# A change to a kernel

A Trainium2 kernel in raw Bass. Each change is traced through the code before it is run; then its result is given, and at the end why.

## The inputs

From the reference program:

~~~python
D_MODEL = 1024
BATCH = 1
SEQ = 512
DEPTH = 1
D_CONV = D_MODEL
CONV_K = 3
HEAD_DIM = 64
N_HEADS = D_MODEL // HEAD_DIM
N_KV_HEADS = 4
GROUP = N_HEADS // N_KV_HEADS
D_ATTN = N_HEADS * HEAD_DIM
D_KV = N_KV_HEADS * HEAD_DIM
WINDOW = 128
BLOCK = 128
ROPE_THETA = 10000.0
D_FF = 2816
N_MOD = 9
EPS = 1e-6
ADA_INIT = 0.5
NEG_INF = -1e30
IN_SPLITS = [D_CONV, D_CONV, D_CONV, D_ATTN, D_KV, D_KV, D_MODEL, D_MODEL]
IN_OFFSETS = [int(o) for o in np.cumsum(IN_SPLITS)[:-1]]
D_IN = int(sum(IN_SPLITS))
MIX_WIDTH = D_MODEL
NSA_WIDTH = MIX_WIDTH // 2
NSA_HEAD_DIM = 64
NSA_HEADS = NSA_WIDTH // NSA_HEAD_DIM
NSA_KV_HEADS = 2
NSA_GROUP = NSA_HEADS // NSA_KV_HEADS
NSA_KV_WIDTH = NSA_KV_HEADS * NSA_HEAD_DIM
CMP_STRIDE = 16
CMP_BLOCK = 2 * CMP_STRIDE
CMP_HIDDEN = 4 * NSA_HEAD_DIM
SEL_BLOCK = 64
N_SELECT = 16
WINDOW_2 = 512
Q_BLOCK = 128
FORCED_SCORE = 1.0e4
MLSTM_WIDTH = MIX_WIDTH - NSA_WIDTH
MLSTM_HEADS = 4
MLSTM_V_DIM = MLSTM_WIDTH // MLSTM_HEADS
def setup_inputs(seed=0):
    out = dict(first_inputs(seed))
    for name, value in second_inputs(seed + 1).items():
        if name != "x":
            out[name + "_2"] = value
    return out
def setup_inputs(seed=0):
    import zlib
    import numpy as np
    out = dict(_drawn_inputs(seed))
    spreads = {}
    factors = {'g_ffn1': 4.738,
     'sinks': 8.0,
     'g_ffn2': 4.909,
     'cmp_pos_k_2': 52.788,
     'cmp_pos_v_2': 7.582,
     'conv_b_2': 6.631,
     'mlstm_norm_2': 3.897,
     'mix_norm_post_2': 3.607,
     'xattn_norm_pre_2': 4.443,
     'mem_norm_2': 2.742,
     'xattn_norm_post_2': 13.285,
     'ffn_norm_pre_2': 11.202,
     'ffn_norm_post_2': 22.535}
    for name, (base, spread) in spreads.items():
        noise = np.random.default_rng([zlib.crc32(name.encode()), seed]).standard_normal(out[name].shape)
        drawn = base * np.exp(spread * noise) if base else spread * noise
        out[name] = __import__('jax').numpy.asarray(drawn.astype(out[name].dtype))
    for name, factor in factors.items():
        out[name] = (out[name] * factor).astype(out[name].dtype)
    return out
~~~

## The kernel

This version passes the check below. Parts that the changes do not touch are left out, as marked.

~~~python
from contextlib import ExitStack
import numpy as np
import concourse.bass as bass
from concourse import mybir
F32 = mybir.dt.float32
F32R = mybir.dt.float32r
ALU = mybir.AluOpType
ACT = mybir.ActivationFunctionType
AX = mybir.AxisListType.X
P = 128
S = 512
D = 1024
DT = D // P
# ... lines 14 to 16 left out
MEM = 256
HD = 64
# ... lines 19 to 21 left out
BLOCK = P * DT * 2 * P
# ... lines 23 to 34 left out
ADA_FIRST = 8
WARM = 3
# ... lines 37 to 57 left out
NDIST = S + P
class Joined:
    def __init__(self, first, second):
        self.first, self.second = first, second
    def __getitem__(self, at):
        rows, t, cut = at
# ... lines 64 to 66 left out
        self.sem, self.names, self.given = sem, names, 0
# ... lines 68 to 74 left out
def build(nc, ten):
    ctx = ExitStack()
    with ctx:
        def sem(name):
            return ctx.enter_context(nc.semaphore(name))
# ... lines 80 to 84 left out
        mods = sb("mods", [P, 72])
        gains = sb("gains", [P, 5, DT])
        negsink = sb("negsink", [P, 16])
        halfnorm = sb("halfnorm", [P, 4])
        c_act = sb("c_act", [P, DT])
        eps, warm = sb("eps", [P, 1]), sb("warm", [P, 1])
# ... lines 91 to 107 left out
        raw = [sb(f"raw{k}", [P, DT, 256]) for k in range(2)]
        w_hi = [sb(f"w_hi{k}", [P, DT, 256], F32R) for k in range(2)]
        with ExitStack() as s:
            ada_slots += [alloc(s, f"ada_slot{b}", [P, 2, D]) for b in (4, 5)]
        w_lo = [sb(f"w_lo{k}", [P, DT, 256], F32R) for k in range(2)]
# ... lines 113 to 121 left out
        square_pair = sb("square", [P, 2, S])
        square = [square_pair[:, k, :] for k in range(2)]
        sumsq = sb("sumsq", [P, S])
# ... lines 125 to 133 left out
        zeros = sb("zeros", [P, 256])
        ones = sb("ones", [P, P])
# ... lines 136 to 138 left out
        ps = ctx.enter_context(nc.psum_tensor("ps", [P, 8, S], F32))
# ... lines 140 to 143 left out
        with ExitStack() as s:
            selector = alloc(s, "selector", [97, NDIST])
            rel = alloc(s, "rel", [97, 8])
            relb = alloc(s, "relb", [97, 8, P])
            biasrow = [alloc(s, f"biasrow{h}", [P, NDIST]) for h in range(8)]
        with ExitStack() as s:
            hid_hi, hid_lo = alloc(s, "hid_hi", [P, 8, S], F32R), alloc(s, "hid_lo", [P, 8, S], F32R)
            y = alloc(s, "y", [P, DT, S])
            with ExitStack() as t:
# ... lines 153 to 155 left out
                ada_acc = [alloc(t, f"ada_acc{k}", [P, D]) for k in range(2)]
# ... lines 157 to 255 left out
        scratch = nc.dram_tensor("bias_rows", (8, P, NDIST), F32, kind="Internal").ap()
# ... lines 257 to 270 left out
        ada_first_in = [sem(f"ada_first_in{b}") for b in range(ADA_FIRST)]
        sel_in, rel_in, mem_in = sem("sel_in"), sem("rel_in"), sem("mem_in")
        raw_in = [sem("raw_in0"), sem("raw_in1")]
        split_hi, split_lo = sem("split_hi"), sem("split_lo")
        block_done, block_used = sem("block_done"), sem("block_used")
        half_done, half_used = sem("half_done"), sem("half_used")
# ... lines 277 to 282 stand in the diff
        sq_ready, sumsq_step = sem("sq_ready"), sem("sumsq_step")
        ms_ready, root_ready = sem("ms_ready"), sem("root_ready")
        rinv_ready, rstd_ready = sem("rinv_ready"), sem("rstd_ready")
        normed_ready, act32_ready, act_ready = sem("normed_ready"), sem("act32_ready"), sem("act_ready")
# ... lines 287 to 295 left out
        relb_ready, brow_sum, brow_copied = sem("relb_ready"), sem("brow_sum"), sem("brow_copied")
# ... lines 297 to 399 left out
        def turned_to(g, rows, width):
# ... lines 401 to 404 left out
            bank = 4 + g % 2 if items[g][0] == "local" else 4
            return ps[0:rows, bank, :].rearrange("p (a n) -> p a n", a=2)[:, :, 0:width]
        HALF = S // 2
# ... lines 408 to 411 left out
        def quad(k, row, column):
            bank = (2 * k, 2 * k + 1, 4 + 2 * k, 5 + 2 * k)[row]
            return ps[:, bank, HALF * column:HALF * column + HALF]
        def quad_row(k, row):
            bank = (2 * k, 2 * k + 1, 4 + 2 * k, 5 + 2 * k)[row]
# ... lines 417 to 443 left out
        def _(sp):
            def load(p, k, stored=None):
                at = 2 * p + k if stored is None else stored
                src = ten["weights"][bass.ds(at * BLOCK, BLOCK)]
                sp.dma_start(raw[k][:].rearrange("p t n -> p (t n)"),
                             src.rearrange("(p n) -> p n", p=P)).then_inc(raw_in[k], 16)
            def next_load(p, k, stored=None):
                sp.wait_ge(split_lo, 2 * p + k - 1)
                load(p, k, stored)
            def load_ada(b, k):
                src = ten["ada"][bass.ds(b * BLOCK, BLOCK)]
                sp.dma_start(ada_raw[k][:].rearrange("p t n -> p (t n)"),
                             src.rearrange("(p n) -> p n", p=P)).then_inc(ada_in[k], 16)
            def next_ada(b, k):
                sp.wait_ge(ada_step, 2 * b - 2)
                load_ada(b, k)
            def load_first(b):
                sp.dma_start(ada_slots[b][:].rearrange("p u n -> p (u n)"),
                             ten["ada"][b * BLOCK:(b + 1) * BLOCK].rearrange("(p n) -> p n", p=P)) \
                    .then_inc(ada_first_in[b], 16)
            for u in range(2):
                sp.dma_start(rel[64 * u:64 * u + 32, :], ten["rel"]).then_inc(rel_in, 16)
            sp.dma_start(selector[64:97, :], ten["selector"]).then_inc(sel_in, 16)
            sp.dma_start(x[:], ten["x"]).then_inc(x_in, 16)
            load_first(0)
            load_first(1)
            sp.dma_start(ident, ten["consts"][:, 0:P]).then_inc(ident_in, 16)
            for b in range(2, ADA_FIRST):
                load_first(b)
            load(0, 0)
            load(0, 1)
            sp.wait_ge(brow_copied, 8)
# ... lines 476 to 481 stand in the diff
            next_ada(ADA_FIRST + 2, 0)
            sp.dma_start(consts[:, P:], ten["consts"][:, P:]).then_inc(consts_in, 16)
            for e, name in enumerate(("w2k", "w2v")):
                sp.dma_start(w2[:, e], ten[name].rearrange("(i p) n -> p i n", p=P)).then_inc(w2_in, 16)
            late = (ADA_BLOCKS - ADA_FIRST) // 2
            with sp.Fori(2, late) as p:
                for k in range(2):
                    next_load(p, k)
                    next_ada(2 * p + k + ADA_FIRST - 1, 1 - k)
# ... lines 491 to 502 left out
            sp.wait_ge(x_kept, 16)
            sp.wait_ge(block_done, done(SEVEN[-1]))
            sp.dma_start(x[:, 0:6, :].rearrange("p t n -> p (t n)"), kept).then_inc(x_back, 16)
            for k in range(2):
                next_load(NB // 2 - 1, k)
            for i, (h, m, n) in enumerate(TAIL_OUT):
                sp.wait_ge(x_ready, 3 * DT + i + 1)
                sp.dma_start(ten["out"][:, m:m + n, token_half(h)],
                             x[:, m:m + n, token_half(h)]).then_inc(y_out, 16)
            sp.wait_ge(y_out, 16 * len(TAIL_OUT))
        @block.tensor
        def _(pe):
            norms, halves = [0], [0]
            def mm(out, lhsT, rhs, start=True, stop=True):
                return nc.tensor.matmul(out, lhsT, rhs, start=start, stop=stop)
            def mm3(out, a_hi, a_lo, b_hi, b_lo, start=True, stop=True):
                mm(out, a_hi, b_hi, start, False)
                mm(out, a_hi, b_lo, False, False)
# ... lines 521 to 531 stand in the diff
                        pe.wait_ge(ready[0], ready[1] + t + 1)
                    for u in range(2):
                        hi, lo = sources[u]
                        cut = slice(u * P, u * P + P)
                        out = ps[:, 2 * k + u, 0:n]
                        mm(out, w_hi[k][:, t, cut], hi[:, t, 0:n], t == 0, False)
                        mm(out, w_hi[k][:, t, cut], lo[:, t, 0:n], False, False)
                        last = mm(out, w_lo[k][:, t, cut], hi[:, t, 0:n], False, t == tiles - 1)
                last.then_inc(block_done, 1)
            def block_by_halves(b, offset):
                k = b % 2
                for t in range(DT):
                    if t == 0:
                        pe.wait_ge(early_lo, 1)
                        pe.wait_ge(block_used, b + 1 - offset)
                    if t == 4:
                        pe.wait_ge(split_lo, b + 1)
# ... lines 549 to 555 left out
            def seven_products(p, k, idx, offset):
# ... lines 557 to 579 left out
                pe.wait_ge(block_used, b + 1 - offset)
# ... lines 581 to 583 left out
                pe.wait_ge(t_low, 4 * idx - 1)
# ... lines 585 to 587 left out
                pe.wait_ge(t_low, 4 * idx)
                product(quad(k, 0, 1), weight(0, up), tokens(0, late)).then_inc(block_done, 1)
            def last_block(b, hi, lo, tiles=DT, offset=0, begin=None):
                k = b % 2
                pe.wait_ge(split_lo, b + 1)
# ... lines 593 to 607 left out
            def block_tm(p, k, hi, lo, tokens=NT, offset=0, between=None):
                b = 2 * p + k
                pe.wait_ge(split_lo, b + 1)
                pe.wait_ge(block_used, b + 1 - offset)
                for i in range(tokens):
                    if between is not None and i == tokens // 2:
                        between()
                    out = ps[:, 2 * k + i // 2, (i % 2) * 256:(i % 2) * 256 + 256]
                    cut = slice(i * P, i * P + P)
                    for t in range(DT):
                        mm(out, hi[:, t, cut], w_hi[k][:, t, :], t == 0, False)
                        mm(out, lo[:, t, cut], w_hi[k][:, t, :], False, False)
                        last = mm(out, hi[:, t, cut], w_lo[k][:, t, :], False, t == DT - 1)
                last.then_inc(block_done, 1)
            def keep_warm(n):
                for _ in range(n):
                    mm(ps[:, 6, 0:P], ones[:], zeros[:, 0:P])
            def stream(n):
                for _ in range(n):
                    mm(ps[:, 6, 0:256], ones[:].bitcast(F32R), zeros[:].bitcast(F32R))
            def add_columns(src, blocks=NT, stop=False):
                for i in range(blocks):
                    last = mm(ps[:, 4, i:i + 1], src[:, i * P:i * P + P], ones[:, 0:1], False,
                              stop and i == blocks - 1)
                return last
            def begin_stats(blocks=NT):
                mm(ps[:, 4, 0:blocks], zeros[:, 0:P], ones[:, 0:blocks], True, False)
                pe.wait_ge(sumsq_step, 5 * (norms[0] + 1))
                add_columns(sumsq, blocks)
            def begin_stats_alone():
                nn = norms[0]
                mm(ps[:, 4, 0:NT], zeros[:, 0:P], ones[:, 0:NT], True, False)
                for t in range(6):
                    pe.wait_ge(sq_ready, DT * nn + t + 1)
                    last = add_columns(square[t % 2] if t else sumsq)
                    if t:
                        last.then_inc(sumsq_step, 1)
            def end_sums(blocks=NT, dense=False):
                nn = norms[0]
                pe.wait_ge(sq_ready, DT * nn + DT - 1)
                add_columns(square[0], blocks)
                stream(6 * dense)
                pe.wait_ge(sq_ready, DT * nn + DT)
                add_columns(square[1], blocks, stop=True).then_inc(ms_ready, 1)
# ... lines 652 to 665 left out
            def begin_two_stats():
                mm(ps[:, 4, 0:2 * NT], zeros[:, 0:P], ones[:, 0:2 * NT], True, False)
                pe.wait_ge(sumsq_step, 5 * (norms[0] + 1))
# ... lines 669 to 691 left out
            def begin_three_stats(part):
# ... lines 693 to 702 left out
                for i in range(NT):
                    at = e * NT + i
                    mm(ps[:, 4, at:at + 1], sums[:, i * P:i * P + P], ones[:, 0:1], False, False)
            def three_stats():
                nn = norms[0]
                for e in range(2):
                    pe.wait_ge(sq_ready, DT * nn + DT - 1 + e)
# ... lines 710 to 712 left out
                    for i in range(NT):
                        at = 2 * NT + i
# ... lines 715 to 726 left out
            def two_blocks(b0, base, offset):
                for t in range(DT + 1):
                    for k, tile in ((0, t), (1, t - 1)):
                        if not 0 <= tile < DT:
                            continue
                        if tile == 0:
                            pe.wait_ge(split_lo, b0 + k + 1)
                            pe.wait_ge(block_used, b0 + k + 1 - offset)
                        pe.wait_ge(act_ready, base + tile + 1)
                        for u in range(2):
                            cut = slice(u * P, u * P + P)
                            out = ps[:, 2 * k + u, :]
                            mm(out, w_hi[k][:, tile, cut], act_hi[:, tile, :], tile == 0, False)
                            mm(out, w_hi[k][:, tile, cut], act_lo[:, tile, :], False, False)
                            last = mm(out, w_lo[k][:, tile, cut], act_hi[:, tile, :], False, tile == DT - 1)
                        if k == 0 and tile == 3:
# ... lines 743 to 754 stand in the diff
                pe.wait_ge(ada_folded, g - 1)
                for c in range(4):
                    last = mm(ps[32 * c:32 * c + 32, 7, g * DT:g * DT + DT], quarter_sum[:],
                              ada_part[g % 2][:, c:32:4])
                last.then_inc(ada_sum, 1)
            def token_tail(b, tiles):
                def products(k, u, h, first=0, end=tiles):
                    cut = slice(u * P, u * P + P)
                    out, tokens = tail_bank(k, u, h), token_half(h)
                    for t in range(first, end):
# ... lines 765 to 768 left out
                def sums(h, src, stop=False):
                    for i in range(2):
                        at = 2 * h + i
# ... lines 772 to 777 left out
                def half_rstd(h):
                    pe.wait_ge(rinv_ready, norms[0] + 1)
                    for i in range(2):
                        at = 2 * h + i
# ... lines 782 to 785 left out
                for k in range(2):
                    pe.wait_ge(split_lo, b + k + 1)
# ... lines 788 to 803 left out
                products(1, 1, 1, tiles - 1).then_inc(tail_done, 1)
# ... lines 805 to 809 left out
            def ffn(idx, b0, act_base, offset=0, begin=None, paired=False, tail=False):
                src = [(act_hi, act_lo)] * 2
                hid = [(hid_hi, hid_lo)] * 2
                ada = idx == 0
                groups = iter([None, *range(2, 9)] if ada else [])
                for third, n in enumerate(THIRDS):
                    s = (b0 + 12 * third) // 2
                    for first, end in gu_loops(n, ada):
                        if paired and third == 0:
                            two_blocks(b0, act_base, offset)
                            block_by_halves(b0 + 2, offset)
                            block_fm(s + 1, 1, src, offset=offset)
                            first = 2
# ... lines 823 to 828 stand in the diff
                                    block_fm(s + i, k, src, (act_ready, act_base), offset=offset)
                        if plain < end:
                            with pe.Fori(plain, end) as i:
                                for k in range(2):
                                    seven_products(s + i, k, idx, offset)
                        g = next(groups, None)
                        if g is not None:
                            ada_folded_columns(g)
                    s += n // 2
                    ready = hid_ready, hid_base(idx, third)
# ... lines 839 to 852 left out
            def attention(g0, g1, fill=None, behind=None, ahead=None):
                def part(r):
# ... lines 855 to 857 left out
                    if c == 0 and u == 0:
                        pe.wait_ge(split_lo, b + 1)
                        if m:
                            pe.wait_ge(block_used, used(b - 1))
                    if c == 0 and u == 1:
                        pe.wait_ge(half_used, halves[0])
# ... lines 864 to 933 left out
                def product(g):
# ... lines 935 to 952 left out
                    tiles = key_tiles(g)
# ... lines 954 to 1021 left out
                for g in range(g0, g1):
# ... lines 1023 to 1027 left out
                    if behind is not None and g >= g1 - 2:
                        behind(g - g1 + 2, 0, 4)
                product(g1 - 1)
            for k in range(START):
                pe.wait_ge(filled, 1)
# ... lines 1033 to 1063 stand in the diff
            with pe.Fori(0, 6) as i:
                for k in range(2):
                    block_fm(AT["conv"] // 2 + i, k, act, (act_ready, 8))
            mix = [(act_hi, act_lo), (hid_hi, hid_lo)]
            with pe.Fori(0, 4) as i:
                for k in range(2):
                    block_fm(AT["zconv"] // 2 + i, k, mix, (hid_ready, FT))
# ... lines 1071 to 1097 left out
            pe.wait_ge(split_lo, AT["misc"] + 1)
# ... lines 1099 to 1315 left out
        def _(act):
            norms = [0]
            count = {"normed": 0, "half": 0}
            def fn(out, in_, func=ACT.Copy, **kw):
                return nc.scalar.activation(out, in_, func, **kw)
# ... lines 1321 to 1334 left out
            def squares(t, src, n=S):
                nn = norms[0]
                if t == 0:
                    if nn:
                        act.wait_ge(ms_ready, nn)
                    fn(sumsq[:, 0:n], src, ACT.Square).then_inc(sq_ready, 1)
                    norms[0] += 1
                    return
                nn -= 1
                if t == DT - 2:
                    fn(warm[:], eps[:, 0:1], ACT.Sqrt)
                if t >= 3 or nn:
                    act.wait_ge(sumsq_step, 5 * nn + max(0, t - 2))
                fn(square[t % 2][:, 0:n], src, ACT.Square).then_inc(sq_ready, 1)
# ... lines 1349 to 1352 left out
            def prenorm(shift=None, first=0, end=DT, after=None, full=None):
                for t in range(first, end):
                    if after is not None and t:
                        after(t - 1)
                    act.wait_ge(normed_ready, count["normed"] + 1)
                    count["normed"] += 1
                    if shift is None:
                        source = gained[t % 4] if full is None else full[:, t, :]
                        fn(act_hi[:, t, :], source).then_inc(act32_ready, 1)
                    else:
                        fn(act_hi[:, t, :], gained[t % 4], ACT.Identity,
                           bias=shift[:, t:t + 1]).then_inc(act32_ready, 1)
# ... lines 1365 to 1544 left out
            def attention(g0, g1, fill=None, ahead=None):
# ... lines 1546 to 1556 left out
                def copy(g):
# ... lines 1558 to 1565 left out
                    rows, width = min(nkeys(g), P), P * len(key_tiles(g))
# ... lines 1567 to 1599 left out
                if items[g0][0] == "sparse":
# ... lines 1601 to 1604 left out
                    for a in range(g0, g1, 3):
# ... lines 1606 to 1634 left out
                        if items[a] == ("sparse", 2, 3, 0):
                            act.wait_ge(block_used, used(AT["mo"] + 1))
                            fn(mo[:], mo[:], ACT.Tanh, scale=0.5).then_inc(ca.sem, ca.one("mo"))
# ... lines 1638 to 1642 left out
                    if g > g0:
                        outs(g - 1)
                outs(g1 - 1)
            act.dma_start(cols[:], ten["cols"]).then_inc(cols_in, 16)
# ... lines 1647 to 1673 stand in the diff
                if t == 0:
                    act.wait_ge(raw_in[1], 16)
                if t < 4:
# ... lines 1677 to 1683 stand in the diff
            prenorm(mods[:, 24:32])
            for i in range(4):
                for u in range(2):
# ... lines 1687 to 1701 left out
            for r in range(5):
# ... lines 1703 to 1709 left out
                fn(unrot[b % 2][:], ps[:, 2 * (b % 2):2 * (b % 2) + 2, :],
                   scale=-HD ** -0.5 if r < 4 else 1.0).then_inc(unrot_ready, 1)
# ... lines 1712 to 1783 left out
            rows = scratch.rearrange("h p n -> h (p n)")[:, P - 1:P - 1 + P * (NDIST - 1)]
# ... lines 1785 to 1883 left out
            for q in range(4):
                hi_next(AT["xq"] + q)
                pair = slice(2 * q, 2 * q + 2)
                fn(mn_hi[:, pair, :], kx[:, pair, :]).then_inc(qk_hi, 1)
                act.wait_ge(block_done, done(AT["xq"] + q))
                fn(qx_hi[:, pair, :], ps[:, 2 * (q % 2):2 * (q % 2) + 2, :],
                   scale=-MEM ** -0.5).then_inc(qk_hi, 1)
# ... lines 1891 to 1895 left out
            fn(root[:, NT:], twosum[:, NT:], ACT.Sqrt, bias=eps[:, 0:1], scale=1.0 / D).then_inc(froot_ready, 1)
            prenorm(full=act_full3)
            act.wait_ge(x_ready, 3 * DT)
            act.dma_start(kept, x[:, 0:6, :].rearrange("p t n -> p (t n)")).then_inc(x_kept, 16)
# ... lines 1900 to 1910 stand in the diff
                if t == 3:
                    pool.wait_ge(split_lo, 1)
                ins = nc.gpsimd.tensor_tensor(w_lo[1][:, pair, :], raw[1][:, pair, :],
                                              w_hi[1][:, pair, :].bitcast(F32), ALU.subtract)
                if t == 3:
                    ins.then_inc(split_lo, 1)
# ... lines 1917 to 1924 left out
            def sum_square(t):
                pool.wait_ge(sq_ready, DT * XPRE_NORM + t + 1)
                if t > 1:
                    pool.wait_ge(sumsq_step, 5 * XPRE_NORM + t - 1)
                nc.gpsimd.tensor_tensor(sumsq[:], sumsq[:], square[t % 2][:], ALU.add).then_inc(sumsq_step, 1)
# ... lines 1930 to 1943 left out
            pool.wait_ge(split_lo, b)
            for t in range(4):
                pair = slice(2 * t, 2 * t + 2)
                ins = nc.gpsimd.tensor_tensor(w_lo[1][:, pair, :], raw[1][:, pair, :],
                                              w_hi[1][:, pair, :].bitcast(F32), ALU.subtract)
            ins.then_inc(split_lo, 1)
        @block.vector
        def _(dve):
# ... lines 1952 to 1975 left out
            def add_squares(t, n=S):
                nn = norms[0]
                if t in (0, DT - 2, DT - 1):
                    return
                dve.wait_ge(sq_ready, DT * nn + t + 1)
                if t > 1:
                    dve.wait_ge(sumsq_step, 5 * nn + t - 1)
                v.tensor_tensor(sumsq[:, 0:n], sumsq[:, 0:n], square[t % 2][:, 0:n],
                                ALU.add).then_inc(sumsq_step, 1)
# ... lines 1985 to 1998 left out
            def prenorm_pair(gain, first):
# ... lines 2000 to 2003 left out
                for t in range(first, first + 2):
                    count["act32"] += 1
                    dve.wait_ge(act32_ready, count["act32"])
                    v.tensor_tensor(act_lo[:, t, :], gained[t % 4], act_hi[:, t, :].bitcast(F32),
                                    ALU.subtract).then_inc(act_ready, 1)
            def prenorm(gain, shift=None, begin=None):
                def low(t):
                    dve.wait_ge(act32_ready, count["act32"] - DT + t + 1)
                    high = act_hi[:, t, :].bitcast(F32)
                    if shift is None:
                        ins = v.tensor_tensor(act_lo[:, t, :], gained[t % 4], high, ALU.subtract)
                    else:
                        ins = v.scalar_tensor_tensor(out=act_lo[:, t, :], in0=gained[t % 4],
                                                     scalar=shift[:, t:t + 1], in1=high,
                                                     op0=ALU.add, op1=ALU.subtract)
# ... lines 2019 to 2029 stand in the diff
                low(DT - 2)
                low(DT - 1)
            def scaled(t, name):
# ... lines 2033 to 2039 left out
            def update_last(b, gate, third):
                k = b % 2
                for u in range(2):
# ... lines 2043 to 2049 left out
                    if gate is not None:
                        ins = v.scalar_tensor_tensor(out=x[:, m, :], in0=sums, scalar=gate[:, m:m + 1],
                                                     in1=x[:, m, :], op0=ALU.mult, op1=ALU.add)
                    elif third == 0:
                        ins = v.tensor_copy(y[:, m, :], sums)
                    else:
                        ins = v.tensor_tensor(y[:, m, :], y[:, m, :], sums, ALU.add)
                    ins.then_inc(block_used if u else half_used, 1)
            def update(p, k, m, gate, third):
# ... lines 2059 to 2066 left out
                for u in range(2):
                    at = slice(m + u, m + u + 1) if isinstance(m, int) else bass.ds(m + u, 1)
# ... lines 2069 to 2087 left out
            def ada_fold(g):
                dve.wait_ge(ada_step, DT * (g + 1))
                turned_sums = act32[:].rearrange("p a n -> p (a n)")
                v.transpose(turned_sums, ada_acc[g % 2][:]).then_inc(ada_turned, 1)
                dve.wait_ge(ada_turned, g - 1)
                if g >= 4:
                    dve.wait_ge(ada_sum, g - 1)
                v.tensor_reduce(ada_part[g % 2][:], turned_sums.rearrange("p (b i) -> p b i", i=32),
                                AX, ALU.add).then_inc(ada_folded, 1)
            def ada_start(g):
                if g < 4:
                    dve.wait_ge(ada_sum, g - 1)
                else:
                    dve.wait_ge(ada_folded, g - 3)
                v.memset(ada_acc[g % 2][:], 0.0).then_inc(ada_zero, 1)
                dve.wait_ge(ada_zero, g - 1)
            def ada_block(g, i, k):
                slot = ada_raw[k]
                dve.wait_ge(ada_in[k], 16 * (2 * g + i - 3))
                for u in range(2):
                    t = 4 * i + 2 * k + u
                    at = slice(t, t + 1) if isinstance(t, int) else bass.ds(t, 1)
                    dve.wait_ge(ada_step, DT * g + t)
# ... lines 2111 to 2137 stand in the diff
                link(v.tensor_tensor(mods[:, cut], ps[:, 7, cut], col("b_ada", 8 * first, 8 * (end - first)),
                                     ALU.add))
            def gain(i, scale, name):
                return v.scalar_tensor_tensor(out=gains[:, i, :], in0=mods[:, 8 * scale:8 * scale + 8],
                                              scalar=1.0, in1=col(name, 0, DT), op0=ALU.add,
                                              op1=ALU.mult)
            def token_tail(b0, tiles):
                def add_y(i, m, h, sums, n=2):
                    dve.wait_ge(tail_done, i)
                    at = y[:, m:m + n, token_half(h)]
                    v.tensor_tensor(at, at, sums.rearrange("p (a n) -> p a n", a=n),
                                    ALU.add).then_inc(tail_used, 1)
                def sum_half(h):
                    at = sumsq[:, token_half(h)]
                    dve.wait_ge(tail_square, 3 if h else 1)
                    for u in range(2):
                        ins = v.tensor_tensor(at, at, tail_squares(2 * h)[:, u * HALF:u * HALF + HALF], ALU.add)
                        if u == 0:
                            link(ins)
                    ins.then_inc(tail_summed, 1)
# ... lines 2158 to 2170 left out
                def add_half(h, m, at, n=2):
# ... lines 2172 to 2174 left out
                    dve.wait_ge(v_step, at)
# ... lines 2176 to 2213 left out
            def ffn(b0, gate, ada=False, gained=False, second_split=False, tail=False):
                offset = 4 if gate is None else 0
                groups = iter(range(2, 9) if ada else [])
                for third, n in enumerate(THIRDS):
# ... lines 2218 to 2220 left out
                    for first, end in gu_loops(n, ada):
# ... lines 2222 to 2224 left out
                        def step(i, k):
# ... lines 2226 to 2234 left out
                            at = slice(2 * i + k, 2 * i + k + 1) if isinstance(i, int) else bass.ds(2 * i + k, 1)
# ... lines 2236 to 2274 left out
            def ffn_seven(idx, b0, gate):
# ... lines 2276 to 2279 left out
                def low_half(b, half):
                    k = b % 2
                    tiles = slice(4 * half, 4 * half + 4)
# ... lines 2283 to 2286 left out
                def low(b):
                    p, k = divmod(b, 2)
                    dve.wait_ge(split_hi, b + 1)
                    ins = v.tensor_tensor(w_lo[k][:], raw[k][:], w_hi[k][:].bitcast(F32), ALU.subtract)
                    if b not in SEVEN:
                        ins.then_inc(split_lo, 1)
# ... lines 2293 to 2403 left out
            def attention(g0, g1, fill=None, take_half=None, ahead=None):
# ... lines 2405 to 2426 left out
                def norm(g):
# ... lines 2428 to 2434 left out
                    for a in range(2):
                        gate = None
                        if ph == "sparse":
                            at = 1 + 3 * j + br + 12 * a
# ... lines 2439 to 2527 left out
            for h in range(8):
                rows = slice(64 * (h % 2), 64 * (h % 2) + 33)
                last = v.tensor_scalar(relb[rows, h, :], ones[rows, :], rel[rows, h:h + 1], None,
                                       ALU.mult)
            last.then_inc(relb_ready, 1)
# ... lines 2533 to 2552 stand in the diff
            v.tensor_tensor(quarter_sum[:], ada_part[0][:], ada_part[1][:],
                            ALU.add).then_inc(quarter_ready, 1)
            dve.wait_ge(quarter_ready, 1)
            dve.wait_ge(brow_out, 16 * 8)
            ffn(AT["ffn1"], gains[:, 3], ada=True, second_split=True)
# ... lines 2558 to 2560 left out
            v.tensor_scalar(gains[:, 4, :], mods[:, 64:72], 0.5, None, ALU.mult) \
# ... lines 2562 to 2608 left out
            def rotated_low(r):
                dve.wait_ge(qk_hi, r + 1)
                if r < 4:
                    pair = slice(2 * r, 2 * r + 2)
# ... lines 2613 to 2679 left out
            def take(b, out, scale=None):
                lo_next(b)
                dve.wait_ge(block_done, done(b))
                if scale is None:
                    ins = v.tensor_copy(out, banks(b))
                else:
                    ins = v.tensor_scalar(out, banks(b), scale, None, ALU.mult)
# ... lines 2687 to 3038 left out
    rows, n = w.shape
# ... lines 3040 to 3050 left out
        first = 0
# ... lines 3052 to 3064 left out
    rows = heads_to_rows(local_head, 16)
# ... lines 3066 to 3084 left out
    rows = heads_to_rows(sparse_head, 8)
# ... lines 3086 to 3129 left out
        src = m + HD // 2 if d < HD // 2 else m - HD // 2
# ... lines 3131 to 3147 left out
    half = buckets // 2
# ... lines 3149 to 3155 left out
def kernel(**inputs):
# ... lines 3157 to 3172 left out
    ten = {name: nc.dram_tensor(f"in_{name}", value.shape, F32, kind="ExternalInput").ap()
           for name, value in arrays.items()}
    ten["out"] = nc.dram_tensor("result", (P, DT, S), F32, kind="ExternalOutput").ap()
# ... lines 3176 to 3179 left out
~~~

## The check

Each version is built for the chip and then run in the instruction-level simulator with its race detector on. The run must end, and the outputs must be finite and agree with the reference within bounds. A version can fail by a data race, a semaphore race, a deadlock, NaN or inf, wrong values, a read of memory that it has not written, or a refusal by the build. The simulator fills memory that was never written with NaN and refuses most reads of bytes that still belong to an earlier tile. The race detector takes semaphore waits and drains, with what follows from them, as order. Queue order serves between TensorE's matmuls and transposes, except in the row-tile case below; on another engine it does not order a compute instruction's write after an earlier compute instruction's read, whatever the distance. It also counts as data races, when nothing orders them, two engines on one PSUM bank and 32-partition quadrant, reads included; two matmuls from different row tiles of one tiling mode into one bank and quadrant; and two Pool instructions in which different Q7 cores both read or both write the same 16 partitions, the cores being counted from each operand's start partition. A wait on an engine's compute instruction covers its earlier compute instructions. Most reads of SBUF or PSUM bytes last written under another tensor's name are refused, padding included.

## Change 1, to the kernel above

~~~diff
--- before.py
+++ after.py
@@ -277,6 +277,7 @@
         ada_in = [sem("ada_in0"), sem("ada_in1")]
         ada_step, ada_sum = sem("ada_step"), sem("ada_sum")
         ada_zero = sem("ada_zero")
+        first_lo = sem("first_lo")
         quarter_ready, ada_turned, ada_folded = sem("quarter_ready"), sem("ada_turned"), sem("ada_folded")
         filled, v_step = sem("filled"), sem("v_step")
         c_ready, mods_ready = sem("c_ready"), sem("mods_ready")
@@ -476,6 +477,7 @@
             for h in range(8):
                 sp.dma_start(scratch[h], biasrow[h][:]).then_inc(brow_out, 16)
             next_load(1, 0)
+            sp.wait_ge(ada_sum, 2)
             next_ada(ADA_FIRST, 0)
             next_ada(ADA_FIRST + 1, 1)
             next_load(1, 1)
@@ -521,11 +523,17 @@
                 return mm(out, a_lo, b_hi, False, stop)
             def wait(steps, name):
                 pe.wait_ge(steps.sem, steps.at(name))
-            def block_fm(p, k, sources, ready=None, tiles=DT, n=S, offset=0, between=None):
+            def block_fm(p, k, sources, ready=None, tiles=DT, n=S, offset=0, between=None,
+                         halves=False):
                 b = 2 * p + k
-                pe.wait_ge(split_lo, b + 1)
+                if halves:
+                    pe.wait_ge(first_lo, 1)
+                else:
+                    pe.wait_ge(split_lo, b + 1)
                 pe.wait_ge(block_used, b + 1 - offset)
                 for t in range(tiles):
+                    if halves and t == 4:
+                        pe.wait_ge(split_lo, b + 1)
                     if between is not None and t == 2:
                         between()
                     if ready is not None:
@@ -743,12 +751,35 @@
                             last.then_inc(early_used, 1)
                         if tile == DT - 1:
                             last.then_inc(block_done, 1)
-            def ada_columns(g):
-                pe.wait_ge(ada_step, DT * (g + 1))
-                for j in range(DT):
-                    last = mm(ps[:, 7, g * DT + j:g * DT + j + 1], ada_acc[g % 2][:, j * P:j * P + P],
-                              ones[:, 0:1])
-                last.then_inc(ada_sum, 1)
+            def ada_products(b, warm=0):
+                g, i = divmod(b, 4)
+                out = ps[:, 7, g * DT:g * DT + DT]
+                if b == 0:
+                    pe.wait_ge(c_ready, 1)
+                    mm(ps[:, 7, 0:2 * DT], zeros[:, 0:P], ones[:, 0:2 * DT], True, False)
+                if i == 3:
+                    pe.wait_ge(ada_step, DT * (g + 1))
+                    for j in range(DT):
+                        mm(out[:, j:j + 1], ada_acc[g][:, j * P:j * P + P], ones[:, 0:1], False, False)
+                stream(warm)
+                pe.wait_ge(ada_first_in[b], 16)
+                for u in range(2) if i == 3 else (1,):
+                    t = 2 * i + u
+                    for j in range(DT):
+                        last = mm(out[:, j:j + 1], ada_slots[b][:, u, j * P:j * P + P], c_act[:, t:t + 1],
+                                  False, (g, t, j) == (1, DT - 1, DT - 1))
+                    if u == 0:
+                        stream(3)
+                if i == 3:
+                    last.then_inc(ada_sum, 1)
+            def bias_row_sum(h):
+                if h >= 3:
+                    pe.wait_ge(brow_copied, h - 2)
+                k = 2 * (h % 3)
+                rows = slice(64 * (h % 2), 64 * (h % 2) + 33)
+                for first, end in ((0, S), (S, NDIST)):
+                    last = mm(ps[:, k + first // S, 0:end - first], relb[rows, h, :], selector[rows, first:end])
+                last.then_inc(brow_sum, 1)
             def ada_folded_columns(g):
                 if g == 2:
                     pe.wait_ge(quarter_ready, 1)
@@ -823,6 +854,10 @@
                         plain = end
                         if idx >= 1:
                             plain = 2 if third == 0 else 0
+                        if (idx, third, first) == (0, 0, 0):
+                            block_fm(s, 0, src, (act_ready, act_base), offset=offset, halves=True)
+                            block_fm(s, 1, src, offset=offset)
+                            first = 1
                         if plain > first:
                             with pe.Fori(first, plain) as i:
                                 for k in range(2):
@@ -1033,31 +1068,31 @@
                 mm(ps[:, 6, k:k + 1], ones[:], ones[:, 0:1]).then_inc(block_done, 1)
             pe.wait_ge(sel_in, 32)
             pe.wait_ge(relb_ready, 1)
-            for pair in range(4):
-                if pair >= 2:
-                    pe.wait_ge(brow_copied, 2 * pair - 2)
-                k = 4 * (pair % 2)
-                for first, end in ((0, S), (S, NDIST)):
-                    for u in range(2):
-                        rows = slice(64 * u, 64 * u + 33)
-                        last = mm(ps[:, k + 2 * u + first // S, 0:end - first],
-                                  relb[rows, 2 * pair + u, :], selector[rows, first:end])
-                last.then_inc(brow_sum, 1)
+            for h in range(6):
+                bias_row_sum(h)
+            ada_products(0)
+            bias_row_sum(6)
+            bias_row_sum(7)
+            ada_products(1)
             pe.wait_ge(brow_copied, 8)
             begin_stats()
+            stream(6)
             pe.wait_ge(sq_ready, DT)
             add_columns(square[0])
             add_columns(square[1], stop=True).then_inc(ms_ready, 1)
-            ada_columns(0)
+            ada_products(2, 6)
+            ada_products(3, 6)
             pe.wait_ge(ident_in, 16)
             pe.wait_ge(rinv_ready, 1)
             for i in range(NT):
                 last = mm(ps[:, 5, i * P:i * P + P], rinv[:, i:i + 1].to_broadcast([P, P]), ident)
             last.then_inc(rstd_ready, 1)
             norms[0] += 1
-            keep_warm(4 * WARM)
-            ada_columns(1)
-            keep_warm(5 * WARM)
+            ada_products(4, 6)
+            ada_products(5, 8)
+            ada_products(6, 8)
+            ada_products(7, 12)
+            stream(20)
             ffn(0, AT["ffn1"], 0)
             act = [(act_hi, act_lo)] * 2
             stats(begun=True)
@@ -1647,27 +1682,24 @@
             act.dma_start(selector[0:33, :], ten["selector"]).then_inc(sel_in, 16)
             act.wait_ge(cols_in, 16)
             fn(c_act[:], col("c", 0, DT), ACT.Silu).then_inc(c_ready, 1)
-            def bias_rows(pair):
-                act.wait_ge(brow_sum, pair + 1)
-                for u in range(2):
-                    k = 4 * (pair % 2) + 2 * u
-                    fn(biasrow[2 * pair + u][:], ps[:, k:k + 2, :].rearrange("p a n -> p (a n)")[:, 0:NDIST],
-                       scale=-1.0).then_inc(brow_copied, 1)
+            def bias_row(h):
+                act.wait_ge(brow_sum, h + 1)
+                k = 2 * (h % 3)
+                fn(biasrow[h][:], ps[:, k:k + 2, :].rearrange("p a n -> p (a n)")[:, 0:NDIST],
+                   scale=-1.0).then_inc(brow_copied, 1)
+            for h in range(3):
+                bias_row(h)
             act.wait_ge(x_in, 16)
-            for t in range(3):
+            squares(0, x[:, 0, :])
+            for t in range(1, 6):
                 squares(t, x[:, t, :])
-            bias_rows(0)
-            squares(3, x[:, 3, :])
-            bias_rows(1)
-            squares(4, x[:, 4, :])
-            bias_rows(2)
-            squares(5, x[:, 5, :])
-            bias_rows(3)
+                bias_row(t + 2)
             squares(6, x[:, 6, :])
             squares(7, x[:, 7, :])
             take_root()
-            act.wait_ge(raw_in[0], 16)
-            for u in range(2):
+            def first_hi_half(u):
+                if u == 0:
+                    act.wait_ge(raw_in[0], 16)
                 half = slice(4 * u, 4 * u + 4)
                 fn(w_hi[0][:, half, :], raw[0][:, half, :]).then_inc(split_hi if u else first_hi, 1)
             def second_hi(t):
@@ -1677,7 +1709,7 @@
                     pair = slice(2 * t, 2 * t + 2)
                     fn(w_hi[1][:, pair, :], raw[1][:, pair, :]).then_inc(split_hi if t == 3 else second_quarter, 1)
             act.wait_ge(mods_ready, 1)
-            prenorm(mods[:, 0:8], after=second_hi)
+            prenorm(mods[:, 0:8], after=lambda t: first_hi_half(t) if t < 2 else second_hi(t - 2))
             ffn(AT["ffn1"], x, second_split=True)
             take_root()
             act.wait_ge(mods_ready, 2)
@@ -1900,11 +1932,6 @@
             ffn_seven(2, AT["ffn3"], y)
         @block.gpsimd
         def _(pool):
-            for t in range(1, DT - 2):
-                pool.wait_ge(sq_ready, t + 1)
-                if t > 1:
-                    pool.wait_ge(sumsq_step, t - 1)
-                nc.gpsimd.tensor_tensor(sumsq[:], sumsq[:], square[t % 2][:], ALU.add).then_inc(sumsq_step, 1)
             for t in range(4):
                 pool.wait_ge(split_hi if t == 3 else second_quarter, 2 if t == 3 else t + 1)
                 pair = slice(2 * t, 2 * t + 2)
@@ -2019,11 +2046,10 @@
                     ins.then_inc(act_ready, 1)
                 count["act32"] += DT
                 for t in range(DT):
-                    if begin is not None and t == 1:
-                        begin()
-                        low(0)
-                    if t >= 2 and (begin is None or t > 2):
+                    if t >= 2:
                         low(t - 2)
+                        if begin is not None and t < 4:
+                            begin(t - 2)
                     v.scalar_tensor_tensor(out=gained[t % 4], in0=x[:, t, :], scalar=gain[:, t:t + 1],
                                            in1=ps[:, 5, :], op0=ALU.mult,
                                            op1=ALU.mult).then_inc(normed_ready, 1)
@@ -2111,27 +2137,23 @@
                     v.scalar_tensor_tensor(out=ada_acc[g % 2][:], in0=slot[:, u, :],
                                            scalar=c_act[:, at], in1=ada_acc[g % 2][:],
                                            op0=ALU.mult, op1=ALU.add).then_inc(ada_step, 1)
-            def ada_first_block(b):
+            def ada_first_tile(b):
+                g, i = divmod(b, 4)
                 dve.wait_ge(ada_first_in[b], 16)
-                acc = ada_acc[b // 4]
-                for u in range(2):
-                    t = 2 * (b % 4) + u
-                    if t == 0:
-                        ins = v.tensor_scalar(acc[:], ada_slots[b][:, u, :], c_act[:, t:t + 1], None,
-                                              ALU.mult)
-                    else:
-                        dve.wait_ge(ada_step, 2 * b + u)
-                        ins = v.scalar_tensor_tensor(out=acc[:], in0=ada_slots[b][:, u, :],
-                                                     scalar=c_act[:, t:t + 1], in1=acc[:],
-                                                     op0=ALU.mult, op1=ALU.add)
-                    ins.then_inc(ada_step, 1)
+                at = c_act[:, 2 * i:2 * i + 1]
+                if i == 0:
+                    ins = v.tensor_scalar(ada_acc[g][:], ada_slots[b][:, 0, :], at, None, ALU.mult)
+                else:
+                    dve.wait_ge(ada_step, DT * g + 3 * i)
+                    ins = v.scalar_tensor_tensor(out=ada_acc[g][:], in0=ada_slots[b][:, 0, :], scalar=at,
+                                                 in1=ada_acc[g][:], op0=ALU.mult, op1=ALU.add)
+                ins.then_inc(ada_step, 2 if i == 2 else 3)
             def first_low(u):
                 dve.wait_ge(split_hi if u else first_hi, 1)
                 half = slice(4 * u, 4 * u + 4)
-                ins = v.tensor_tensor(w_lo[0][:, half, :], raw[0][:, half, :],
-                                      w_hi[0][:, half, :].bitcast(F32), ALU.subtract)
-                if u == 1:
-                    ins.then_inc(split_lo, 1)
+                v.tensor_tensor(w_lo[0][:, half, :], raw[0][:, half, :],
+                                w_hi[0][:, half, :].bitcast(F32),
+                                ALU.subtract).then_inc(split_lo if u else first_lo, 1)
             def modulation(first, end):
                 dve.wait_ge(ada_sum, end)
                 cut = slice(8 * first, 8 * end)
@@ -2533,20 +2555,25 @@
             for k in range(START):
                 v.memset(nmx[k][:], 0.0).then_inc(block_used, 1)
             dve.wait_ge(c_ready, 1)
-            for b in range(6):
-                ada_first_block(b)
+            add_squares(1)
+            add_squares(2)
+            ada_first_tile(0)
+            add_squares(3)
+            add_squares(4)
+            add_squares(5)
+            for b in (1, 2):
+                ada_first_tile(b)
             norms[0] += 1
             dve.wait_ge(root_ready, 1)
             v.reciprocal(rinv[:, 0:NT], root[:, 0:NT]).then_inc(rinv_ready, 1)
-            ada_first_block(6)
-            ada_first_block(7)
-            first_low(0)
+            for b in (4, 5, 6):
+                ada_first_tile(b)
             modulation(0, 2)
             gain(0, 1, "g_ffn1").then_inc(mods_ready, 1)
             v.tensor_scalar(negsink[:], col("sinks", 0, 16), -1.0, None, ALU.mult)
             dve.wait_ge(mods_ready, 1)
             dve.wait_ge(rstd_ready, 1)
-            prenorm(gains[:, 0], mods[:, 0:8], begin=lambda: first_low(1))
+            prenorm(gains[:, 0], mods[:, 0:8], begin=first_low)
             dve.wait_ge(ident_in, 16)
             link(v.tensor_tensor(ada_part[0][:], ident[:, 0:32], ident[:, 32:64], ALU.add))
             link(v.tensor_tensor(ada_part[1][:], ident[:, 64:96], ident[:, 96:P], ALU.add))
~~~

### Trace

1. The hunks, in order.
- New semaphore `first_lo`.
- SP: `sp.wait_ge(ada_sum, 2)` before `next_ada(ADA_FIRST, 0)`.
- `block_fm` gains `halves`: it waits on `first_lo`, then on `split_lo` at t = 4.
- PE: `ada_columns` becomes `ada_products` (bank 7, slots, `c_act`), and `bias_row_sum(h)` is new (banks 0 to 5).
- PE `ffn`: pair 0 is peeled out of the loop.
- PE start: new order, with `stream` into bank 6.
- ACT: `bias_row(h)`, and `first_hi_half` moves into `prenorm`.
- Pool: the `sumsq` loop is removed.
- DVE `prenorm`: `begin(t - 2)` at t = 2 and 3.
- DVE: `ada_first_tile` adds 3, 3, 2 to `ada_step`; `first_low` increments `first_lo` or `split_lo`.
- DVE start: takes `add_squares` 1 to 5 and tiles 0, 1, 2, 4, 5, 6.

2. Does every product enter the sum once? There are sixteen t rows over two groups. For i = 0, 1, 2, DVE takes slot row u = 0 (t = 0, 2, 4) and PE takes u = 1 (t = 1, 3, 5). For i = 3, PE takes both rows (t = 6, 7). PE also adds `ada_acc[g]` times `ones`. Slot as stationary against `c_act[:, t:t + 1]` gives the sum over partitions of slot times c, the same quantity as before. Each is counted once.

3. `ada_step` by hand. b=0 gives 3; b=1 waits `DT*0+3` = 3 and gives 6; b=2 waits 6 and gives 8. b=4 gives 11; b=5 waits 11 and gives 14; b=6 waits 14 and gives 16. PE waits 8 at b=3 and 16 at b=7. The later `ada_block` waits start from 16, as before. DVE's read after write on `ada_acc` is therefore covered each time. An increment of 3 is unusual: the Trainium skill's overview lists compute semaphores as stepping by 1. It names no refusal, and no printed line shows the builder limiting it, so a doubt remains.

4. Bank 7 bits. At b=0, `mm(ps[:, 7, 0:2 * DT], zeros..., True, False)` clears the bank, writes zero to 16 columns and sets their bits. All later products pass False and accumulate. `stream` starts groups only in bank 6, so it cannot clear bank 7's bits; the PSUM page confines `first_mm` to its bank and quadrants. No other start lands in bank 7 until `ada_folded_columns(2)`, which waits `quarter_ready`, issued by DVE after `modulation(0, 2)`. DVE reads columns 0:16 after `ada_sum` 2, when the last product is complete. Closed.

5. Bias rows. Slots h%3 give bank pairs 0-1, 2-3, 4-5. h=3 waits `brow_copied` 1, h=5 waits 3, h=7 waits 5; each means that head h-3 has been copied. Row tiles alternate between partitions 0 and 64, but neighbours are in different banks, and reuse of a bank lies behind ACT's copy. ACT reads one pair while PE writes another. `begin_stats` enters bank 4 after `brow_copied` 8, and the rstd matmuls enter bank 5 later still. Closed.

6. Could the start deadlock? ACT does rows 0 to 2, squares 0 and 1, row 3, square 2, row 4, square 3 (needs `sumsq_step` 1), row 5, and so on to row 7. DVE's `add_squares(1)` needs `sq_ready` 2 and `add_squares(2)` needs 3; tile 0 needs only a DMA and `c_ready`. PE needs `c_ready` and slot 0 before heads 6 and 7, and both loads are issued before SP waits `brow_copied` 8. `add_squares(5)` gives step 5, PE raises `ms_ready`, and ACT takes the root. PE then needs `ada_step` 8 from tiles 0, 1, 2, which DVE issues before `root_ready`. Tiles 4 to 6 follow `rinv_ready`. There is no cycle.

7. Squares. Pool's removed loop carried the waits `sq_ready` t+1 and `sumsq_step` t-1; `add_squares` has the same with nn = 0. Square 3 overwrites `square[1]` after step 1, square 6 overwrites `square[0]` after step 4, and square 7 after step 5. DVE increments `norms[0]` only afterwards. PE reads `sumsq` at 5. Closed.

8. Slot aliases. Slots 4 and 5 share the space of the two `w_lo` buffers, 8 KiB each. Is a slot overwritten while PE still reads it? `first_low(0)` formerly preceded `modulation`; now both halves follow its `ada_sum` 2 wait. Pool writes `w_lo[1]` after `second_quarter`, which ACT raises after `mods_ready` 1 and so after `ada_sum` 2. Activations are written after the same point. SP's new wait holds `ada_raw`. The remaining slot layouts are left out; the printed writers after that point are covered.

9. ACT's `after` calls for indices 0 to 6 become first halves 0 and 1, then `second_hi` 0 to 4, whose body acts only for t < 4. Thus `first_hi` reaches 1, `split_hi` 1, then 2, as Pool expects. ACT produces half 0 before waiting for `normed_ready` 2, and half 1 before waiting for 3. DVE at t=2 has issued two normed tiles and needs half 0; at t=3 it has issued three and needs half 1. Both are reachable.

10. `gained` reuse: DVE at t=4 writes `gained[0]`. Is its own `low(0)` read ordered? `low(2)` waits `act32_ready` 3; ACT got there through `normed_ready` 3, raised by a DVE instruction after `low(0)`. ACT's read is also covered. All eight lows still run: t = 2 to 7 gives 0 to 5, then 6 and 7.

11. The peeled pair. Block 0 waits `first_lo` 1 (half 0 of `w_hi` through DVE's `first_hi` wait), `act_ready` per tile, and `split_lo` 1 at t=4. Block 1 waits `split_lo` 2 from Pool, whose increment follows its wait for 1; activations were all awaited in block 0. The loop resumes at pair 1, so indices do not repeat. `next_load(1, 0)` rewrites `raw[0]` at `split_lo` 1, a DVE instruction later than half 0's read; ACT's reads precede through `split_hi`. Closed.

12. Next SP wait: `ada_sum` 2 needs slots already requested and nothing SP does later. `ada_start(2)` clears `ada_acc[0]` after `ada_sum` 1, and g=3 waits 2, so PE's accumulator reads are finished. `stream` operands are constants covered by `filled`.

13. Weighing: no printed line leaves an access open. The riskiest new access is PE's late read of slots 4 and 5 against `w_lo`, closed by `dve.wait_ge(ada_sum, end)` ahead of `first_low`. The increments of 3 and the unprinted slot layout leave modest doubt. The forecast is that the version passes.

Verdict before the run: it passes the check (chance of passing: 85 in 100).

### Result

The version passed the check. It also gave the right result on a Trainium2 chip.

## Why change 1 passed

A near version failed with a data race:

~~~text
PsumBankConflict: PSUM bank conflict (core 0): PE WRITE(ps) and the earlier PE WRITE(ps) both use PSUM bank 1, partitions 0-31, and nothing orders them: the earlier instruction is PE instruction #4 and engine PE is only synchronized with PE instructions through #0. PSUM collision: two Tensor Engine matmuls from different row tiles (stationary operands at SBUF partitions 64 and 0, tiling mode 64x128) write the same PSUM bank quadrant (partitions 0-127 and 0-127) without ordering. The PE array runs different row tiles of one tiling mode concurrently; on trn2 this is NRT error 1004 (PSUM_COLLISION) at 4 or more fp32 columns per matmul and silently wrong sums at 1-2 columns.
[cut]
~~~

From that version to this one (the hunks that bear on the fault; 5 others are left out):

~~~diff
--- before.py
+++ after.py
@@ -770,18 +770,14 @@
                                   False, (g, t, j) == (1, DT - 1, DT - 1))
                     if u == 0:
-                        stream(3, 3)
-                last.then_inc(ada_sum if i == 3 else ada_used, 1)
-            def bias_row_sums(pair):
-                if pair >= 2:
-                    pe.wait_ge(brow_copied, 2 * pair - 2)
-                k = 4 * (pair % 2)
-                pieces = (((k, 0, 0, S), (k + 1, 0, S, NDIST)),
-                          ((k + 1, P, 0, S - P), (k + 2, 0, S - P, NDIST)))
-                for piece in range(2):
-                    for u in range(2):
-                        rows = slice(64 * u, 64 * u + 33)
-                        bank, at, first, end = pieces[u][piece]
-                        last = mm(ps[:, bank, at:at + end - first],
-                                  relb[rows, 2 * pair + u, :], selector[rows, first:end])
+                        stream(3)
+                if i == 3:
+                    last.then_inc(ada_sum, 1)
+            def bias_row_sum(h):
+                if h >= 3:
+                    pe.wait_ge(brow_copied, h - 2)
+                k = 2 * (h % 3)
+                rows = slice(64 * (h % 2), 64 * (h % 2) + 33)
+                for first, end in ((0, S), (S, NDIST)):
+                    last = mm(ps[:, k + first // S, 0:end - first], relb[rows, h, :], selector[rows, first:end])
                 last.then_inc(brow_sum, 1)
             def ada_folded_columns(g):
@@ -1073,12 +1069,13 @@
             pe.wait_ge(sel_in, 32)
             pe.wait_ge(relb_ready, 1)
-            for pair in range(3):
-                bias_row_sums(pair)
+            for h in range(6):
+                bias_row_sum(h)
             ada_products(0)
-            bias_row_sums(3)
+            bias_row_sum(6)
+            bias_row_sum(7)
             ada_products(1)
             pe.wait_ge(brow_copied, 8)
             begin_stats()
-            stream(6, 3)
+            stream(6)
             pe.wait_ge(sq_ready, DT)
             add_columns(square[0])
@@ -1686,21 +1683,16 @@
             act.wait_ge(cols_in, 16)
             fn(c_act[:], col("c", 0, DT), ACT.Silu).then_inc(c_ready, 1)
-            def bias_rows(pair):
-                act.wait_ge(brow_sum, pair + 1)
-                for u in range(2):
-                    k = 4 * (pair % 2)
-                    rows = ps[:, k:k + 3, :].rearrange("p a n -> p (a n)")
-                    fn(biasrow[2 * pair + u][:], rows[:, u * NDIST:u * NDIST + NDIST],
-                       scale=-1.0).then_inc(brow_copied, 1)
-            bias_rows(0)
+            def bias_row(h):
+                act.wait_ge(brow_sum, h + 1)
+                k = 2 * (h % 3)
+                fn(biasrow[h][:], ps[:, k:k + 2, :].rearrange("p a n -> p (a n)")[:, 0:NDIST],
+                   scale=-1.0).then_inc(brow_copied, 1)
+            for h in range(3):
+                bias_row(h)
             act.wait_ge(x_in, 16)
-            for t in range(3):
+            squares(0, x[:, 0, :])
+            for t in range(1, 6):
                 squares(t, x[:, t, :])
-            bias_rows(1)
-            squares(3, x[:, 3, :])
-            bias_rows(2)
-            squares(4, x[:, 4, :])
-            squares(5, x[:, 5, :])
-            bias_rows(3)
+                bias_row(t + 2)
             squares(6, x[:, 6, :])
             squares(7, x[:, 7, :])
~~~

The easiest break is in the bias rows. Even heads use `relb[rows, h, :]` at partitions 0 to 32 and odd heads at 64 to 96, two row tiles that the PE array runs concurrently. The message and the PSUM page give the rule: matmuls from different row tiles of one tiling mode may not write one bank and quadrant without ordering.

The near version packed two heads into three banks. For pair 0, `(k + 1, P, 0, S - P)` puts head 1's first 384 columns into bank 1 at column 128, and `(k + 1, 0, S, NDIST)` then puts head 0's last 128 columns there. No wait stands between them. The message fits: bank 1, stationary operands at partitions 64 and 0. It numbers only the earlier instruction, #4, but it also says that PE was synchronized only through #0. Pair 2, the next to write bank 1, first waits on `brow_copied`, so the pair named is this one.

Here `k = 2 * (h % 3)` gives each head its own two banks: 0-1, 2-3, 4-5. Within a head both matmuls use one row tile. Reuse three heads later does change parity, as from head 0 to head 3 in bank 0, but `pe.wait_ge(brow_copied, h - 2)` holds the PE until ACT has copied head h-3, and ACT copies only after `act.wait_ge(brow_sum, h + 1)`. That chain orders the old matmuls before the new ones.

The trace in hindsight. The forecast was right. Step 5 decided it: its waits (head 3 on 1, head 5 on 3, head 7 on 5) recount correctly, and it names both row tiles, the separate banks and ACT's copy. Step 13 ranked the `w_lo` alias as riskiest, while the near run shows the bank sharing is the sharper risk; step 5 had closed it.

The result settles step 3's doubt: increments of 3 and 2 on `ada_step` build and run. Step 8 rested partly on the unprinted layout of the remaining slots, and step 12 on `filled` covering the stream constants, whose writers are not printed.

To carry over. When small-K matmuls at partitions 0 and 64 are repacked over PSUM banks, list bank and row tile for each one in issue order, and for every bank and quadrant used by both row tiles in one tiling mode find a semaphore chain through the earlier matmul's completion or an explicit drain between them.
